# A change to a kernel

A Trainium2 kernel in Tile. Each change is traced through the code before it is run; then its result is given, and at the end why.

## The inputs

From the reference program:

~~~python
D_MODEL = 1024
BATCH = 1
SEQ = 256
DEPTH = 1
DEC_BATCH = 1
DEC_SEQ = 1024
PAST_LEN = 128
F32 = jnp.float32
RMS_EPS = 1e-6
N_MEM = 256
MLA_HEADS = 8
MLA_NOPE = 64
MLA_ROPE = 32
MLA_QK = MLA_NOPE + MLA_ROPE
MLA_V = 64
Q_LORA = 384
KV_LORA = 256
ROPE_THETA = 10000.0
Q_BLOCK = 128
RW_HEADS = 8
RW_HEAD = 64
RW_DIM = RW_HEADS * RW_HEAD
DECAY_LORA = 64
AAA_LORA = 64
GATE_LORA = 128
RW_COLS = 3 * RW_DIM + 2 * DECAY_LORA + 2 * AAA_LORA + GATE_LORA
LNX_EPS = 64e-5
X_HEADS = 4
X_HEAD = 128
X_DIM = X_HEADS * X_HEAD
N_BRANCH = 3
MLA_COLS = Q_LORA + KV_LORA + MLA_ROPE
IN_COLS = MLA_COLS + RW_COLS + X_DIM + N_BRANCH * D_MODEL
D_FF = 2816
kernel_name = 'hybrid_mla_rwkv7_memxattn_convffn_encoder'
~~~

The reference program's inputs, by name, type and shape:

~~~text
x_prompt: float32 [1, 256, 1024]
x_sample: float32 [1, 1024, 1024]
mem_prompt: float32 [1, 256, 1024]
mem_sample: float32 [1, 256, 1024]
norm_mix_g: float32 [1, 1024]
w_in: float32 [1, 1024, 6176]
q_norm_g: float32 [1, 384]
w_uq: float32 [1, 384, 768]
kv_norm_g: float32 [1, 256]
w_ukv: float32 [1, 256, 1024]
mla_qn_g: float32 [1, 96]
mla_kn_g: float32 [1, 96]
w_o_a: float32 [1, 512, 1024]
mu_prev: float32 [1, 1920]
mu_next: float32 [1, 1920]
w0_f: float32 [1, 512]
w2_f: float32 [1, 64, 512]
a0_f: float32 [1, 512]
a2_f: float32 [1, 64, 512]
w0_b: float32 [1, 512]
w2_b: float32 [1, 64, 512]
a0_b: float32 [1, 512]
a2_b: float32 [1, 64, 512]
g2: float32 [1, 128, 512]
k_k: float32 [1, 512]
k_a: float32 [1, 512]
r_k: float32 [1, 8, 64]
lnx_g: float32 [1, 512]
lnx_b: float32 [1, 512]
w_o_b: float32 [1, 512, 1024]
mem_norm_g: float32 [1, 1024]
w_mkv: float32 [1, 1024, 1024]
x_qn_g: float32 [1, 128]
x_kn_g: float32 [1, 128]
w_o_c: float32 [1, 512, 1024]
w_out: float32 [1, 1024, 1024]
norm_ffn_g: float32 [1, 1024]
w_up: float32 [1, 1024, 5632]
conv_w: float32 [1, 3, 2816]
conv_b: float32 [1, 2816]
w_down: float32 [1, 2816, 1024]
~~~

## The kernel

This version passes the check below. Parts that the changes do not touch are left out, as marked.

~~~python
import itertools
import numpy as np
import concourse.bass as bass
import concourse.tile as tile
from concourse import mybir
F32 = mybir.dt.float32
F32R = mybir.dt.float32r
AF = mybir.ActivationFunctionType
ALU = mybir.AluOpType
AX = mybir.AxisListType
PSUM = bass.MemoryType.PSUM
DRAM = bass.MemoryType.DRAM
D = 1024
NS, NP = 1024, 256
T = NS + NP
NT = T // 128
# ... lines 17 to 21 left out
C = 64
# ... lines 23 to 26 left out
def _vec_layout():
    at = 0
    for name, n in [
        ("g_mix", 8), ("g_ffn", 8), ("g_q", 3), ("g_kv", 2), ("g_mem", 8), ("mu_p", 15), ("mu_n", 15),
        ("k_k", 4), ("k_a", 4), ("r_k", 4),
        ("lnx_g", 4), ("lnx_b", 4), ("cw0", NF), ("cw1", NF), ("cw2", NF), ("cb", NF),
        ("x_qn", 1), ("x_kn", 1), ("qn", 1), ("kn", 1), ("kn2", 1),
        ("b_lora", 16),
    ]:
        VEC[name] = (at, n)
        at += n
# ... lines 38 to 45 stand in the diff
    def mark(self, name, after=0.0):
        self.at[name] = self.now + after
    def when(self, name, after=0.0):
        return self.at[name] + after if name in self.at else None
    def run(self, lanes):
        need = {x: next(x, None) for x in lanes}
        while any(need.values()):
            ready = []
            for n, x in enumerate(lanes):
                t = need[x][1]() if need[x] else None
                if t is not None:
# ... lines 57 to 68 stand in the diff
class Kern:
    AHEAD = 8
    LOOK = 3
    RW = [12, 13, 0, 1, 14, 11, 8, 9, 4, 5, 6, 7, 3, 10, 2]
    SEG = [(1, 1), (3, 2), (1, 0), (1, 0), (2, 3), (5, 1), (2, 2)]
    FG = [2] + [3] * 6 + [2]
    def __init__(self, tc, io):
        self.tc, self.nc, self.io = tc, tc.nc, io
    def pool(self, name, bufs=1, space=None, side=None):
        kw = {}
        if space is not None:
            kw["space"] = space
        if side is not None:
            kw["side"] = side
        if space is not DRAM:
            kw["reuse_waits"] = "tile"
        return self.tc.tile_pool(name=name, bufs=bufs, **kw)
    def vec(self, name, j=0):
        a, n = VEC[name]
        return self.vt[:, a + j : a + j + 1]
    def split(self, x, hi, lo, eh="act", el="pool"):
        nc = self.nc
        if eh == "act":
            nc.scalar.copy(out=hi, in_=x)
        else:
            nc.vector.tensor_copy(out=hi, in_=x)
        (nc.gpsimd if el == "pool" else nc.vector).tensor_sub(out=lo, in0=x, in1=hi.bitcast(F32))
    def mm3(self, ps, lh, ll, rh, rl, first, last):
        mm = self.nc.tensor.matmul
        mm(ps, lhsT=lh, rhs=rh, start=first, stop=False)
        mm(ps, lhsT=ll, rhs=rh, start=False, stop=False)
        mm(ps, lhsT=lh, rhs=rl, start=False, stop=last)
    def load_w(self, pool, src, shape, tag, eh="act", el="pool", bufs=2, sbufs=2, fpool=None):
        f = (fpool or pool).tile(shape, F32, tag=tag + "f", name=tag + "f", bufs=sbufs)
        self.nc.sync.dma_start(out=f, in_=src)
        h = pool.tile(shape, F32R, tag=tag + "h", name=tag + "h", bufs=bufs)
        l = pool.tile(shape, F32R, tag=tag + "l", name=tag + "l", bufs=bufs)
        self.split(f, h, l, eh, el)
        return h, l
    def rstd_cols(self, pool, ss, n, inv, eps, tag, mx=None):
        nc = self.nc
        ms = pool.tile([128, n], F32, tag=tag + "ms", name=tag + "ms", bufs=2)
        if mx is None:
# ... lines 112 to 117 left out
    def setup(self, cpool, dpool):
        nc, io = self.nc, self.io
# ... lines 120 to 145 left out
        self.bon = cpool.tile([128, NT, 2, 8], F32, name="bon")
        for name, shape in [
            ("rk", [4, NT, 128, 3, 128]), ("lora", [2, 128, T]),
            ("vS", [2, NT, 128, 4, 64]), ("g7T", [4, 128, T]), ("gT", [24, 128, T]),
            ("qT", [8, 96, T]), ("kaT", [8, 96, T]), ("vA", [NT, 128, 512]), ("xqT", [4, 128, T]),
            ("mkT", [4, 128, 512]), ("mvS", [4, 128, 512]),
            ("den", [12, T]), ("rden", [12, T]),
            ("yS", [2, NT, 128, 512]), ("oaT", [4, 128, T]), ("obT", [4, 128, T]), ("ocT", [4, 128, T]),
# ... lines 154 to 156 left out
    def tok_sum(self, pt, sq, cn, K=128, w=1):
        st = pt.tile([128, 512], F32, tag="tr", name="nst")
        for i in range(cn // 128):
            rhs = self.ones[:K] if w == 1 else self.blk2
            self.nc.tensor.matmul(
                st[:, w * i : w * i + w], lhsT=sq[:K, i * 128 : (i + 1) * 128], rhs=rhs, start=True, stop=True
            )
        return st
# ... lines 165 to 180 left out
    def parts(self, p, x, cn, K=128):
        hi = p.tile([128, 512], F32R, tag="sqh", name="sqh", bufs=2)
        lo = p.tile([128, 512], F32R, tag="sql", name="sql", bufs=2)
        self.split(x[:K, :cn], hi[:K, :cn], lo[:K, :cn])
        return hi, lo
    def col_sum(self, parts, cn, K=128, ones=None):
        st = self.pt.tile([128, 512], F32, tag="tr", name="nst")
        ones = self.onesr if ones is None else ones
        for z, x in enumerate(parts):
            self.nc.tensor.matmul(st[:, :cn], lhsT=ones[:K], rhs=x[:K, :cn], start=z == 0, stop=z == 1)
        return st[:, :cn]
# ... lines 192 to 221 left out
    def scaled_split(self, x, g, hi, lo):
        nc = self.nc
        nc.scalar.activation(out=hi, in_=x, func=AF.Copy, scale=g)
        nc.vector.scalar_tensor_tensor(out=lo, in0=x, scalar=g, in1=hi.bitcast(F32), op0=ALU.mult, op1=ALU.subtract)
# ... lines 226 to 239 left out
    def w4(self, src):
        if not self.wr:
            self.w4_load()
        name, w = self.wr.pop()
        assert name == src, (name, src)
# ... lines 245 to 247 left out
    def w4_load(self):
        name, m = src = self.wq.pop(0)
        h = self.wp.tile([128, 8, 128], F32R, tag="w4h", name="w4h", bufs=2)
        l = self.wp.tile([128, 8, 128], F32R, tag="w4l", name="w4l", bufs=2)
        for k in (0, 4):
            f = self.wp.tile([128, 4, 128], F32, tag="w4f", name="w4f", bufs=2)
            self.nc.sync.dma_start(out=f, in_=self.io[name][m][:, k : k + 4, :])
            self.split(f, h[:, k : k + 4, :], l[:, k : k + 4, :])
        self.wr.append((src, (h, l)))
    def w4_order(self):
        tok, gt, rw = (lambda m: ("w_tok", m)), iter(range(24)), iter(self.RW)
        g = lambda n: [("w_g", m) for m in itertools.islice(gt, n)]
# ... lines 260 to 263 left out
    def start(self, job):
        self.tick()
        if job is not None:
            self.jobs.append(job)
            self.step(job)
    def step(self, job):
        try:
            next(job)
# ... lines 272 to 276 left out
    def drain(self):
        while self.jobs:
            self.tick()
    def proj(self, src, evac):
        self.projs([self.w4(src)], [evac])
# ... lines 282 to 284 left out
    def projs_(self, ws, evacs):
        for ci, (c0, cn) in enumerate(CH):
# ... lines 287 to 291 left out
    def phase1(self):
        nc, io = self.nc, self.io
        with self.pool("psA", space=PSUM, bufs=4) as pp, self.pool("psT", space=PSUM, bufs=4) as pt:
# ... lines 295 to 305 left out
            next(self.att)
# ... lines 307 to 312 left out
    def norm1(self, p, ci, w=None):
        nc, io = self.nc, self.io
        c0, cn = CH[ci]
        hh, hl = self.h[ci]
# ... lines 317 to 352 left out
        nc, io = self.nc, self.io
        wq = [p.tile([128, 8, 512], F32R, tag=f"m{x}", name=f"xq{x}") for x in "hl"]
# ... lines 355 to 365 left out
        ps = [self.pp.tile([128, 512], F32, tag="mm", name="proj") for h in range(4)]
# ... lines 367 to 381 left out
        for ci in (1, 2):
# ... lines 383 to 392 left out
        nc, io = self.nc, self.io
# ... lines 394 to 424 left out
        nc, io = self.nc, self.io
# ... lines 426 to 428 left out
        ps = self.pt.tile([128, 512], F32, tag="tr", name="tr")
# ... lines 430 to 435 left out
        nc, io = self.nc, self.io
# ... lines 437 to 477 left out
    def latent(self, p, m0, n, gain, stats):
# ... lines 479 to 494 left out
        def job():
            for ci, (c0, cn) in enumerate(CH):
                x = self.parts(p, acc[ci], cn)
                yield
                st = self.col_sum(x, cn)
# ... lines 500 to 513 left out
        self.jobs.append(job)
        self.step(job)
        return hi, lo
    def kv_stats(self, p, ci, lms, r2, t, kro):
# ... lines 518 to 530 left out
        st = self.pt.tile([128, 512], F32, tag="tr", name="skv")
        n = cn // 128
        for i in range(n):
            nc.tensor.matmul(
                st[:, i : i + 1], lhsT=y[0:1, i * 128 : (i + 1) * 128], rhs=self.ones[0:1], start=True, stop=True
            )
        nc.vector.tensor_copy(out=self.skv[:, i0 : i0 + n], in_=st[:, :n])
    def rope_table(self, p, src, gain):
        tab = p.tile([128, NS], F32, tag="rtab", name="rtab", bufs=1)
        self.nc.sync.dma_start(out=tab, in_=src)
        self.nc.vector.tensor_scalar(out=tab, in0=tab, scalar1=self.vec(gain), scalar2=None, op0=ALU.mult)
        return tab
    def q_head(self, p, h, cq):
        nc, io = self.nc, self.io
        if h == 0:
            self.qtab = self.rope_table(p, io["rope_tab"], "qn")
        w = self.load_w(p, io["w_uq"][h], [128, 3, 128], "uw", sbufs=1)
# ... lines 548 to 552 left out
    def q_out(self, p, ps, h, c0, cn):
        nc, io = self.nc, self.io
# ... lines 555 to 565 left out
        st = self.col_sum(x, cn, 96)
        nc.vector.scalar_tensor_tensor(
            out=st, in0=st, scalar=4.0 / EPS, in1=self.fb[:, c0 : c0 + cn], op0=ALU.mult, op1=ALU.add
        )
        yield from self.rsq(sq[0:96, :cn], st[0:96], zs[0:96, :cn], EPS / 384)
        nc.vector.tensor_mul(out=z[0:96, :cn], in0=z[0:96, :cn], in1=sq[0:96, :cn])
        nc.sync.dma_start(out=io["qT"][h][:, c0 : c0 + cn], in_=z[0:96, :cn])
    def k_rope(self, p):
        nc, io = self.nc, self.io
        tab = self.rope_table(p, io["rope_tab"], "kn")
        kro = p.tile([128, T], F32, tag="acth2", name="kro")[0:32]
        def evac(ps, ci, c0, cn):
# ... lines 578 to 587 left out
            st = self.col_sum(x, cn, 32)
            nc.scalar.mul(out=self.fb[:, c0 : c0 + cn], in_=st, mul=1.0 / 96)
        self.proj(("w_tok", 5), evac)
        return kro
    def k_pair(self, p, j, ckv, kro):
        nc, io = self.nc, self.io
        w = self.load_w(p, io["w_ukn"][j], [128, 2, 128], "uw", sbufs=1)
# ... lines 595 to 599 left out
    def k_out(self, p, ps, j, kro, c0, cn):
        nc, io = self.nc, self.io
# ... lines 602 to 606 left out
        nc.vector.tensor_scalar(out=z[:, :cn], in0=ps[:, :cn], scalar1=self.vec("kn2"), scalar2=None, op0=ALU.mult)
        yield
        st = self.col_sum(x, cn, ones=self.blkr)
        nc.vector.scalar_tensor_tensor(
            out=st, in0=st, scalar=1.0 / 96, in1=self.fb[:, cs], op0=ALU.mult, op1=ALU.add
        )
        tmp = p.tile([128, 512], F32, tag="qzs", name="tmp", bufs=2)
        yield from self.rsq(sq[:, :cn], st, tmp[:, :cn])
# ... lines 615 to 621 left out
    def v_half(self, p, a, ckv, skv):
        nc, io = self.nc, self.io
        fs = slice(a * 256, a * 256 + 256)
        w = [self.load_w(p, io["w_uv"][:, k, fs], [128, 256], "uw", sbufs=1) for k in range(2)]
# ... lines 626 to 636 left out
    def rw_tile(self, p, m):
        nc, io = self.nc, self.io
# ... lines 639 to 644 left out
        yield from self.projs_([self.w4(("w_rw", m))], [evac])
        job = self.rw_mix(p, m, raw)
        self.jobs.append(job)
        self.step(job)
    def rw_mix(self, p, m, raw):
# ... lines 650 to 652 left out
        for nm, o in (("mu_p", 0), ("mu_n", 2)):
            nc.vector.scalar_tensor_tensor(
                out=x, in0=raw[:, o : o + 1281], scalar=self.vec(nm, m), in1=x, op0=ALU.mult, op1=ALU.add
            )
        yield from self.rw_out(p, m, x, self.g2)
    def put_T(self, dst, x):
        self.nc.sync.dma_start(out=dst[:, 0:NS], in_=x[:, 0:NS])
        self.nc.sync.dma_start(out=dst[:, NS:T], in_=x[:, NS + 1 : T + 1])
    def put_rk(self, j, n, rows, x, gap):
        dst = self.io["rk"][j].rearrange("i p n t -> p i n t")
# ... lines 663 to 667 left out
    def rw_out(self, p, m, x, g2):
        nc, io = self.nc, self.io
        def at(c):
# ... lines 671 to 673 left out
        elif m < 8:
# ... lines 675 to 677 left out
            kk = p.tile([128, T], F32, tag="kko", name="kko", bufs=2)
            for c0, cn in CH:
                xc = x[:, at(c0) : at(c0) + cn]
                sq = p.tile([128, 512], F32, tag="nsq", name="nsq", bufs=3)
                nc.scalar.activation(out=sq[:, :cn], in_=xc, func=AF.Square, scale=self.vec("k_k", j))
                y = self.parts(p, sq, cn)
                yield
                st = self.col_sum(y, cn, ones=self.blkr)
                nc.vector.tensor_scalar(out=st, in0=st, scalar1=1e-24, scalar2=None, op0=ALU.max)
                tmp = p.tile([128, 512], F32, tag="qzs", name="tmp", bufs=2)
                yield from self.rsq(sq[:, :cn], st, tmp[:, :cn])
                nc.vector.scalar_tensor_tensor(
                    out=kk[:, c0 : c0 + cn], in0=xc, scalar=self.vec("k_k", j), in1=sq[:, :cn],
# ... lines 691 to 694 left out
        elif m < 12:
# ... lines 696 to 698 left out
            for c0, cn in CH:
                n, i0 = cn // 128, c0 // 128
                ps = self.pt.tile([128, 512], F32, tag="tr", name="vt")
                for q in range(n):
                    o = at(c0) + q * 128
# ... lines 704 to 709 left out
        elif m < 14:
# ... lines 711 to 714 left out
        else:
            self.ln_exp(nc.scalar.activation(out=x, in_=x, func=AF.Tanh, scale=0.5))
            nc.vector.tensor_scalar(out=x, in0=x, scalar1=0.5, scalar2=0.5, op0=ALU.mult, op1=ALU.add)
            for j in range(4):
                yield
                go = p.tile([128, T], F32, tag="kko", name="g7o", bufs=2)
                for c0, cn in CH:
                    ps = self.pt.tile([128, 512], F32, tag="tr", name="g7")
                    nc.tensor.matmul(
                        ps[:, :cn], lhsT=g2[:, j * 128 : (j + 1) * 128], rhs=x[:, at(c0) : at(c0) + cn],
                        start=True, stop=True,
                    )
                    nc.scalar.copy(out=go[:, c0 : c0 + cn], in_=ps[:, :cn])
                nc.sync.dma_start(out=io["g7T"][j], in_=go)
    def gate(self, *args, **kw):
        for x in self.gate_(*args, **kw):
            pass
        return x
    def gate_(self, p, pp, tag, m, ci, gtag, gb, keep=False, w=None):
        nc, io = self.nc, self.io
        c0, cn = CH[ci]
        if w is None:
            w = self.w4(("w_g", m)) if ci == 2 else self.load_w(self.wp, io["w_g"][m], [128, 8, 128], "w4", sbufs=2)
        ps = pp.tile([128, 512], F32, tag=tag, name="gt")
        for _ in self.gemm_(w, self.h[ci], 8, ps[:, :cn]):
            yield cn * 3.6 / 1024
        go = p.tile([128, cn], F32, tag=gtag, name="go", bufs=gb)
        nc.vector.tensor_mul(out=go[:, :cn], in0=ps[:, :cn], in1=self.rbc1[ci])
        if keep:
            nc.scalar.activation(out=go[:, :cn], in_=go[:, :cn], func=AF.Tanh, scale=0.5)
        else:
            nc.sync.dma_start(out=io["gT"][m][:, c0 : c0 + cn], in_=go[:, :cn])
        yield go
    def gates_x(self, ci, k, x):
        self.nc.sync.dma_start(
# ... lines 750 to 766 stand in the diff
            w = None
    def neg_max(self, p, pp, tag, qh, kh, keys, w, put):
        nc = self.nc
        parts = [(a, min(512, keys[1] - a)) for a in range(keys[0], keys[1], 512)]
        np_ = len(parts)
        m2 = p.tile([128, 4, 2], F32, tag="m2", name="m2", bufs=4)
        for n in range(w):
            for z, (a, kn) in enumerate(parts):
# ... lines 775 to 786 left out
        for dst, src in zip(put, (nh, nl)):
            nc.sync.dma_start(out=dst.bitcast(F32), in_=src[:, :w].bitcast(F32))
    def recips(self, lo, hi):
        nc, io = self.nc, self.io
        n = (hi - lo) * T // 128
# ... lines 792 to 795 left out
    def attention(self, pm, tag):
        nc, io = self.nc, self.io
        with self.pool("att", side="right") as p:
            kb = [p.tile([128, 2 * T], F32R, name=f"akb{i}") for i in range(2)]
            for t in kb:
                nc.vector.memset(t[96:97, :T].bitcast(F32), 1.0)
                nc.vector.memset(t[96:97, T:].bitcast(F32), 0.0)
# ... lines 803 to 806 left out
            def load(src, th, tl):
# ... lines 808 to 810 left out
                self.split(f[:n, :cn], th, tl, "act", "pool")
            def keys(h):
                return kb[h % 2][:, :T], kb[h % 2][:, T:]
# ... lines 814 to 819 left out
            def queries():
                return [p.tile([128, 512], F32R, tag=f"aq{x}", name=f"aq{x}", bufs=self.LOOK + 1) for x in "hl"]
            def ahead(h, ci):
# ... lines 823 to 833 left out
                nxt.append((qh, ql))
                yield
                ks = (0, NS) if c0 < NS else (NS, T)
# ... lines 837 to 839 left out
            def x_ahead(h, ci):
# ... lines 841 to 850 left out
                nxt.append((qh, ql, nm, self.onesr[r : r + 2]))
# ... lines 852 to 863 left out
            pm, tag, po = self.pa, "at", self.po
# ... lines 865 to 871 left out
            def product(ot, out, cn, lhsT, rhs, start, stop):
                if start:
                    ot.append(po.tile([128, 512], F32, tag="ao", name="ao"))
# ... lines 875 to 887 left out
            def den_c(pf, h, c0, cn):
                dt = pm.tile([128, 512], F32, tag="at", name="dn")
# ... lines 890 to 893 left out
            for x, h, ci in items[:24]:
                qh, ql = nxt.pop(0)
# ... lines 896 to 899 left out
                more = next(aheads, iter(()))
                for n, kt in enumerate(kts):
                    ps = pm.tile([128, 512], F32, tag="at", name="st")
# ... lines 903 to 907 left out
                    if n == 0:
                        next(more, None)
                    e = 64 * (h % 2)
                    args = ot, slice(0, 65), cn, v1[:, kt, e : e + 65], pf[:, :cn], kt == kts[0], kt == kts[-1]
                    late.append([1, lambda args=args: product(*args)])
                    if kt == kts[-1]:
                        late.append([1, lambda args=(ot, h, c0, cn): put_a(*args)])
                    next(more, None)
# ... lines 916 to 918 left out
            while late:
                unit()
            self.recips(0, 8)
            for x, h, ci in items[24:]:
                qh, ql, nm, one = nxt.pop(0)
# ... lines 924 to 928 left out
                more = next(aheads, iter(()))
                for kt in kts:
                    ps = pm.tile([128, 512], F32, tag="at", name="st")
# ... lines 932 to 936 left out
                    pfs.append(pf)
                    unit()
                    if kt == kts[0]:
                        next(more, None)
                    args = ot, slice(0, 128), cn, v[:, kt, :], pf[:, :cn], kt == kts[0], kt == kts[-1]
                    late.append([1, lambda args=args: product(*args)])
                    if kt == kts[-1]:
                        late.append([1, lambda args=(ot, h, c0, cn): put_c(*args)])
                        late.append([1, lambda a=pfs[0][:, :cn], b=pfs[1][:, :cn]: nc.gpsimd.tensor_add(out=a, in0=a, in1=b)])
                        late.append([2, lambda args=(pfs[0], h, c0, cn): den_c(*args)])
                    for _ in range(2):
                        next(more, None)
                    yield cn * 4.4 / 1024
                for _ in more:
                    pass
            while late:
                unit()
        self.recips(8, 12)
# ... lines 955 to 963 stand in the diff
        nc, io = self.nc, self.io
        self.rec = p.tile([128, 8 * T // 128], F32, name="rec")
        self.masks = p.tile([128, 2, 4, C], F32, name="masks")
        nc.sync.dma_start(out=self.masks, in_=io["masks"])
        aux = p.tile([128, 132], F32, name="aux")
        nc.sync.dma_start(out=aux, in_=io["aux"])
        self.xm, self.qm, self.id64 = aux[:, 0:2], aux[:, 2:4], aux[:, 4:68]
        self.n1m = aux[:, 68:132].rearrange("p (y t) -> p y t", y=2)
        self.rk2 = p.tile([128, 4, 2], F32, name="rk2")
        a, _ = VEC["r_k"]
        nc.vector.tensor_mul(
            out=self.rk2, in0=self.vt[:, a : a + 4].unsqueeze(2).to_broadcast([128, 4, 2]),
# ... lines 976 to 1010 left out
    def rwkv_load(self, p, z):
        nc, io = self.nc, self.io
        gr = {"z": z, "lt": self.lt[z % 2]}
        for nm, n in (("agr", 3), ("g43", 2), ("bkt", 2)):
            gr[nm] = [p.tile([128, 4, n, C], F32, tag=nm, name=nm, bufs=self.AHEAD) for j in range(4)]
        gr["dblk"] = p.tile([128, 16, 32], F32, tag="dblk", name="dblk", bufs=1)
        gr["lo"] = p.tile([128, 16, 32], F32, tag="loff", name="loff", bufs=2)
        gr["wc"] = p.tile([128, 16], F32, tag="wc", name="wc", bufs=2)
        for d, i in enumerate(self.tiles_of(z)):
            nc.sync.dma_start(out=gr["lt"][:, d, :], in_=io["lora"][d][:, i * 128 : (i + 1) * 128])
        gr["W"] = [self.rwkv_v(p, z, 0)]
        return gr
    def rwkv_v(self, p, z, step):
        W = p.tile([128, 8, 2, C], F32, tag="W", name="W", bufs=3)
        for d, i in enumerate(self.tiles_of(z)):
            rows = slice(64 * (step ^ d), 64 * (step ^ d) + 64)
            for e in range(2):
                self.nc.sync.dma_start(
                    out=W[64 * (1 - e) : 64 * (1 - e) + 64, 4 * d : 4 * d + 4, e, :], in_=self.io["vS"][e][i][rows]
# ... lines 1030 to 1053 stand in the diff
        HS = (slice(0, 64), slice(64, 128))
        sd = self.sd
        od.mark("s")
        for z, step in itertools.product(range(NT), range(2)):
            yield "ch", lambda: max(od.when(f"i{z}"), od.when("s")) if f"i{z}" in od.at else None
            gr = self.gr[z]
            wc, agr, g43, bkt = (gr[n] for n in ("wc", "agr", "g43", "bkt"))
# ... lines 1061 to 1063 left out
            W = gr["W"][step]
# ... lines 1065 to 1067 left out
            v_.tensor_copy(out=W[HS[1], :, 1, :], in_=sd[HS[1], :, 1, :])
            c1 = pc.tile([128, 8, C], F32, tag="ch", name="ch1")
# ... lines 1070 to 1076 left out
            a_.mul(out=xs, in_=c1, mul=-1.0)
            yp = py.tile([128, 4, 2, C], F32, tag="yp", name="yp")
# ... lines 1079 to 1090 left out
            od.pe(2.1, "ch", 0.3)
            t = od.now
            yield "ch", lambda: t + 0.3
            c1 = pc.tile([128, 8, C], F32, tag="ch", name="ch2")
# ... lines 1095 to 1100 left out
            v_.tensor_copy(out=W[HS[0], :, 0, :], in_=c1[HS[0]])
            a_.copy(out=W[HS[1], :, 1, :], in_=c1[HS[1]])
            od.pe(1.1, "ch", 1.3)
            t = od.now
            yield "ch", lambda: t + 1.3
            c2 = pc.tile([128, 8, C], F32, tag="ch", name="ch3")
# ... lines 1107 to 1112 left out
            for e in range(2):
                v_.tensor_add(out=sd[HS[e], :, e, :], in0=sw[HS[e]], in1=c2[HS[e]])
# ... lines 1115 to 1122 left out
            a_.copy(out=ys, in_=yp.rearrange("p j e f -> p (j e f)"))
            for d, i in enumerate(self.tiles_of(z)):
                nc.sync.dma_start(out=io["yS"][d][i][64 * (step ^ d) : 64 * (step ^ d) + 64], in_=ys[HS[d]])
            od.pe(2.0, "ch", 1.0)
            od.mark("s", 2.0)
            if step == 0:
# ... lines 1129 to 1147 stand in the diff
            a_.activation(
                out=self.dcols(u, 0)[:, d], in_=ps[0][:, d, :].rearrange("p (c s) -> p c s", s=C), func=AF.Tanh, scale=0.5,
                bias=self.lb[:, 0, d, j : j + 1],
            )
        for d in range(2):
            a_.activation(
                out=ta[:, 128 * d : 128 * d + 128], in_=ps[1][:, d, :], func=AF.Tanh, scale=0.5,
                bias=self.lb[:, 1, d, j : j + 1],
            )
        v_.tensor_scalar(out=self.dcols(u, 0), in0=self.dcols(u, 0), scalar1=1.0, scalar2=None, op0=ALU.add)
        for cols, st in ((slice(0, 130), 1), (slice(DB, DB + 130), -1)):
            v_.tensor_tensor_scan(
                out=cum[:, cols][:, ::st], data0=self.cmask[:, cols][:, ::st], data1=u[:, cols][:, ::st], initial=0.0,
                op0=ALU.mult, op1=ALU.add,
            )
        E = p.tile([128, DW], F32, tag="E", name="E", bufs=2)
        Ei = p.tile([128, 256], F32, tag="Ei", name="Ei", bufs=2)
        a_.activation(out=E, in_=cum, func=AF.Exp, scale=-0.5 * DECAY)
        a_.activation(
            out=Ei.rearrange("p (d c s) -> p d c s", d=2, c=2), in_=self.dcols(cum, 0), func=AF.Exp, scale=0.5 * DECAY
        )
# ... lines 1169 to 1174 stand in the diff
        v_, g_, a_ = nc.vector, nc.gpsimd, nc.scalar
        HS = (slice(0, 64), slice(64, 128))
        us = 4 * j
        rk, ta, E, Ei = st
        r, kx = rk[:, 0, :], rk[:, 1:3, :]
        z, lo, dblk, wc = (gr[n] for n in ("z", "lo", "dblk", "wc"))
        agr, g43, bkt = (gr[n][j] for n in ("agr", "g43", "bkt"))
# ... lines 1182 to 1192 left out
        v_.tensor_mul(out=x, in0=x, in1=kx)
        v_.tensor_mul(out=av[:, :, :, 1, :], in0=dc(r), in1=self.dcols(E, 0))
        bk = p.tile([128, 4, 2, C], F32, tag="bk", name="bk", bufs=1)
        v_.tensor_mul(
# ... lines 1197 to 1200 left out
        g_.tensor_mul(
            out=bh.rearrange("p c e s -> p c (e s)"), in0=bk.rearrange("p c e s -> p c (e s)"),
            in1=wc[:, us : us + 4].unsqueeze(2).to_broadcast([128, 4, 2 * C]),
# ... lines 1204 to 1207 left out
        ps = [pr.tile([128, 4, 2, C], F32, tag="pr", name="gram") for e in range(2)]
# ... lines 1209 to 1214 left out
        for e in range(2):
            oh, ia, ir = HS[1 - e], e, 1 - e
            v_.tensor_mul(out=g43[:, :, e, :], in0=ps[e][:, :, ir, :], in1=self.masks[:, 1])
            v_.tensor_mul(out=agr[oh, :, 2 * e, :], in0=ps[e][oh, :, ia, :], in1=self.masks[oh, 0])
            for q in range(2):
                zr = slice(64 * e + 32 * q, 64 * e + 32 * q + 32)
                ts = slice(32 * q, 32 * q + 32)
                a_.copy(out=dblk[zr, us : us + 2, :], in_=ps[e][zr, 0:2, ia, ts])
                a_.copy(
                    out=lo[zr, us + 2 * q : us + 2 * q + 2, :],
                    in_=ps[e][zr, 2 * q : 2 * q + 2, ia, 32 * (1 - q) : 32 * (1 - q) + 32],
                )
        self.od.pe(1.2, "pr", 2.7)
# ... lines 1228 to 1234 stand in the diff
                nc.tensor.matmul(gb[h, c, :], lhsT=agr[h, 2 + c, 2 * e, :], rhs=bk[h, 2 + c, e, :], start=True, stop=True)
        for q in range(4):
            for e in range(2):
                nc.tensor.transpose(
                    ps[e][:, q * C : q * C + C], bh[HS[e], q, :, :].rearrange("p a b -> p (a b)"), self.ident[HS[e], HS[e]]
                )
        for e in range(2):
            for q in range(2):
                zr = slice(64 * e + 32 * q, 64 * e + 32 * q + 32)
# ... lines 1244 to 1253 stand in the diff
            nn = yield from self.rwkv_blocks(p, pr, self.gr[z])
            yield from self.rwkv_beside(p, pc, self.gr[z], nn)
            self.od.mark(f"i{z}", 0.9)
    def rwkv_blocks(self, p, pr, gr):
        nc = self.nc
        v_, g_, a_, dblk = nc.vector, nc.gpsimd, nc.scalar, gr["dblk"]
        Tt = self.Tt[gr["z"] % 2]
        HS = (slice(0, 64), slice(64, 128))
        R = p.tile([128, 16, 32], F32, tag="i1", name="R", bufs=1)
        v_.transpose(out=R, in_=dblk.rearrange("p u (x t) -> p t x u", x=2))
        LX = p.tile([128, 2, 16, 16], F32, tag="i2", name="LX", bufs=1)
        L, X = LX[:, 0], LX[:, 1]
        v_.tensor_scalar(out=L, in0=R[:, :, 16:32], scalar1=self.xm[:, 1:2], scalar2=None, op0=ALU.mult)
        v_.scalar_tensor_tensor(out=L, in0=R[:, :, 0:16], scalar=self.xm[:, 0:1], in1=L, op0=ALU.mult, op1=ALU.add)
# ... lines 1268 to 1270 left out
        for s in range(15):
            ni, w = 15 - s, s + 1
            tv = tm[:, : ni * w].rearrange("p (a b) -> p a b", b=w)
            v_.tensor_mul(
# ... lines 1275 to 1277 left out
            v_.tensor_sub(out=X[:, s + 1 : 16, 0:w], in0=X[:, s + 1 : 16, 0:w], in1=tv)
        Xp = p.tile([128, 16, 2, 16], F32, tag="i1", name="Xp", bufs=1)
        v_.tensor_mul(
# ... lines 1281 to 1284 left out
        v_.transpose(out=P1.rearrange("p u (x t) -> p t x u", x=2), in_=Xp)
        nn = p.tile([128, 16, 64], F32, tag="nn", name="nn", bufs=1)
        od, HZ = self.od, (slice(0, 8), slice(8, 16))
        t0 = od.now
        def wide(x, us, m, tag, name):
            t = p.tile([128, 8, 64], F32, tag=tag, name=name, bufs=1)
            g_.tensor_mul(
                out=t.rearrange("p u (y t) -> p u y t", y=2), in0=x[:, us, :].unsqueeze(2).to_broadcast([128, 8, 2, 32]),
# ... lines 1293 to 1295 left out
        def products(lh, rh, name, hold):
            ps = pr.tile([128, 8, 64], F32, tag="pr", name=name)
# ... lines 1298 to 1300 left out
            od.pe(1.0, "pr", hold)
            return ps
        def put(ps, us, d):
            for x, to in ((d, Tt), (1 - d, nn)):
                to, ps_ = (y.rearrange("p (j d c) s -> p j d c s", d=2, c=2)[:, :, x] for y in (to[:, us], ps))
                a_.copy(out=to, in_=ps_)
        N1 = [wide(dblk, us, self.n1m.unsqueeze(1), f"ia{z}", "N1") for z, us in enumerate(HZ)]
        P1w, P2w = [], []
        for z, us in enumerate(HZ):
            P1w.append(wide(P1, us, self.qm.unsqueeze(1).unsqueeze(3), ("i2", "ib")[z], "P1w"))
        for z in range(2):
            P2w.append(p.tile([128, 8, 64], F32, tag=("i1", "ic")[z], name="P2w", bufs=1))
            v_.transpose(out=P2w[z], in_=P1w[z])
        yield "pr", lambda: t0 + 20.0
        ps = [products(N1[z], P2w[z], "pn1", 1.8) for z in range(2)]
        B1 = []
        for z in range(2):
            B1.append(p.tile([128, 8, 64], F32, tag=f"ia{z}", name="B1", bufs=1))
            v_.scalar_tensor_tensor(
# ... lines 1320 to 1322 left out
        for z, us in enumerate(HZ):
            t1 = od.now
            yield "pr", lambda: t1 + 1.8
            put(products(B1[z], P1w[z], "i32", 1.2), us, 0)
            put(products(P1w[z], B1[z], "i32t", 1.4), us, 1)
        return nn
    def rwkv_beside(self, p, pc, gr, nn):
        nc = self.nc
        v_, a_ = nc.vector, nc.scalar
        lo, Tt = gr["lo"], self.Tt[gr["z"] % 2]
# ... lines 1333 to 1339 left out
        od = self.od
        t0 = od.now
        yield "ch", lambda: t0 + 1.5
        ps = pc.tile([128, 16, 32], F32, tag="ch", name="dp")
# ... lines 1344 to 1349 left out
        od.pe(1.8, "ch", 1.2)
        t1 = od.now
        for e, d, a, b, qs in parts:
            if e == 0:
                a_.mul(out=half(pn[b], d), in_=half(ps[b], d), mul=-1.0)
            else:
                v_.tensor_scalar(out=half(pn[b], d), in0=half(ps[b], d), scalar1=-1.0, scalar2=None, op0=ALU.mult)
        yield "ch", lambda: t1 + 1.2
        ps = pc.tile([128, 16, 32], F32, tag="ch", name="dd")
# ... lines 1359 to 1364 left out
        od.pe(1.8, "ch", 1.2)
        for e, d, a, b, qs in parts:
# ... lines 1367 to 1369 left out
            else:
                v_.tensor_copy(out=out, in_=x)
    def rwkv_out(self, p, pr, i):
        nc, io = self.nc, self.io
        v_, g_, a_ = nc.vector, nc.gpsimd, nc.scalar
# ... lines 1375 to 1382 left out
        zb = self.tiles_of(i)[1]
        v_.tensor_add(out=bt, in0=self.bon[:, i, 0, :], in1=self.bon[:, zb, 1, :])
        def bc(t):
            return t.unsqueeze(2).to_broadcast([128, 8, 64])
        v_.tensor_add(out=y, in0=y, in1=y2)
        g_.tensor_mul(out=vt, in0=vt, in1=bc(bt))
        v_.tensor_add(out=y, in0=y, in1=vt)
        mu = p.tile([128, 8], F32, tag="mu", name="mu", bufs=2)
        v_.reduce_sum(out=mu, in_=y, axis=AX.X)
        v_.tensor_scalar(out=mu, in0=mu, scalar1=1.0 / 64, scalar2=None, op0=ALU.mult)
# ... lines 1393 to 1395 left out
        v_.reduce_sum(out=vr, in_=vt, axis=AX.X)
        rs = self.rstd_cols(p, vr, 8, 1.0 / 64, 64e-5, "ln")
        v_.tensor_mul(out=y, in0=y, in1=bc(rs))
        ps = pr.tile([128, 4, 128], F32, tag="mp", name="yt")
# ... lines 1400 to 1406 left out
        for j in range(4):
            a_.activation(
                out=ob[:, j, :], in_=ps[:, j, :], func=AF.Identity, scale=self.vec("lnx_g", j), bias=self.vec("lnx_b", j)
# ... lines 1410 to 1412 left out
    def merge_in(self, p, br, src, fs, bufs):
        nc, io = self.nc, self.io
        for f in fs:
            oh = p.tile([128, T], F32R, tag="moh", name="moh", bufs=bufs)
            ol = p.tile([128, T], F32R, tag="mol", name="mol", bufs=bufs)
            for ci in (1, 2, 0):
# ... lines 1419 to 1430 left out
                self.split(t[:, :cn], oh[:, cs], ol[:, cs], "act", "dve" if ci == 1 else "pool")
            yield oh, ol
    def merge_w(self, p, br, m):
        return self.load_w(p, self.io["w_o"][br][m], [128, 4, 128], "wo", sbufs=1)
    def merge(self, p, br, m, ci, w, o, merged, parts, pp, g=None):
        nc, io = self.nc, self.io
        c0, cn = CH[ci]
        cs = slice(c0, c0 + cn)
        if g is None:
            g = p.tile([128, 512], F32, tag="mg", name="mg", bufs=5 if br == 1 else 3)
            nc.sync.dma_start(out=g[:, :cn], in_=io["gT"][br * 8 + m][:, cs])
            nc.scalar.activation(out=g[:, :cn], in_=g[:, :cn], func=AF.Tanh, scale=0.5)
        ps = pp.tile([128, 512], F32, tag="mp", name="mg_ps")
# ... lines 1444 to 1450 left out
        elif br == 1:
            nc.gpsimd.tensor_add(out=t, in0=mc, in1=t)
            hi, lo = parts[ci][0][:, m, :], parts[ci][1][:, m, :]
            nc.scalar.activation(out=hi, in_=t, func=AF.Copy, scale=0.5)
            nc.vector.scalar_tensor_tensor(
                out=lo, in0=t, scalar=0.5, in1=hi.bitcast(F32), op0=ALU.mult, op1=ALU.subtract
            )
    def merges(self, gp, ro, mg, pp, merged):
# ... lines 1459 to 1471 stand in the diff
                self.merge(mg, 0, m, ci, w, o, merged, None, pp)
# ... lines 1473 to 1483 stand in the diff
        for m in range(8):
            if m == 4:
                yield
            w = self.merge_w(mg, 2, m)
# ... lines 1488 to 1494 stand in the diff
        self.rbc = p.tile([128, T], F32, name="rbc")
        acc = [p.tile([128, cn], F32, name=f"nacc{ci}") for ci, (c0, cn) in enumerate(CH)]
        for m in range(8):
            w = self.load_w(self.wu, io["w_out"][m], [128, 8, 128], "wu", sbufs=1)
            for ci, (c0, cn) in enumerate(CH):
# ... lines 1500 to 1503 left out
                hh, hl = h2[ci]
# ... lines 1505 to 1512 left out
                for k in range(8 if m == 7 else 0):
                    gk = self.vec("g_ffn", k)
                    nc.scalar.activation(out=hh[:, k, :], in_=x1[:, k, cs], func=AF.Copy, scale=gk)
                    nc.vector.scalar_tensor_tensor(
                        out=hl[:, k, :], in0=x1[:, k, cs], scalar=gk, in1=hh[:, k, :].bitcast(F32),
# ... lines 1518 to 1520 left out
    def out_stats(self, p, pp, acc, ci):
# ... lines 1522 to 1524 left out
        st = self.tok_sum(pp, acc, cn)
        ms = self.small(p, n, "fms")
        nc.vector.tensor_scalar(out=ms, in0=st[:, :n], scalar1=1.0 / D, scalar2=EPS, op0=ALU.mult, op1=ALU.add)
# ... lines 1528 to 1533 left out
    def ffn(self, p, x1, h2, pp, stats):
        nc, io = self.nc, self.io
        f0 = 0
        for nf in self.FG:
            ah = [p.tile([128, FG, cn], F32R, tag=f"ah{ci}", name=f"ah{ci}", bufs=1) for ci, (c0, cn) in enumerate(CH)]
            al = [p.tile([128, FG, cn], F32R, tag=f"al{ci}", name=f"al{ci}", bufs=1) for ci, (c0, cn) in enumerate(CH)]
            for q in range(nf):
                self.ffn_up(p, f0 + q, q, h2, ah, al, pp, stats if f0 + q == 0 else None)
            for m in range(8):
# ... lines 1543 to 1548 left out
                self.split(f[:, :nf, :], wh[:, :nf, :], wl[:, :nf, :])
                for ci, (c0, cn) in enumerate(CH):
# ... lines 1551 to 1560 left out
    def ffn_up(self, p, f, q, h2, ah, al, pp, stats):
        nc, io = self.nc, self.io
# ... lines 1563 to 1573 left out
        def conv():
            c = p.tile([128, 1281], F32, tag="fc", name="fc", bufs=1)
            nc.scalar.activation(
                out=c, in_=raw[:, 1:1282], func=AF.Identity, scale=self.vec("cw1", f), bias=self.vec("cb", f)
            )
            for nm, o in (("cw0", 0), ("cw2", 2)):
                nc.vector.scalar_tensor_tensor(
                    out=c, in0=raw[:, o : o + 1281], scalar=self.vec(nm, f), in1=c, op0=ALU.mult, op1=ALU.add
# ... lines 1582 to 1584 left out
        def value(c, ci, ps):
# ... lines 1586 to 1590 left out
            self.split(cv, ah[ci][:, q, :], al[ci][:, q, :], "act", "pool")
        w = self.load_w(self.wu, io["w_up"][2 * f], [128, 8, 128], "wu", sbufs=1)
        if stats is None:
# ... lines 1594 to 1596 left out
            w = self.load_w(self.wu, io["w_up"][2 * f + 1], [128, 8, 128], "wu", sbufs=1)
# ... lines 1598 to 1600 left out
        ps = [up(w, 0), up(w, 1)]
        next(stats[0])
        ps.append(up(w, 2))
        next(stats[1])
        next(stats[0])
        scale(0, ps[0])
        w = self.load_w(self.wu, io["w_up"][2 * f + 1], [128, 8, 128], "wu", sbufs=1)
        pv = [up(w, 0)]
        next(stats[2])
        next(stats[1])
        scale(1, ps[1])
        pv.append(up(w, 1))
        next(stats[2])
        scale(2, ps[2])
        c = conv()
        pv.append(up(w, 2))
        for ci in range(3):
            value(c, ci, pv[ci])
    def build(self):
        with self.pool("const") as cp, self.pool("scr", space=DRAM) as dp:
# ... lines 1621 to 1623 left out
            wctx = self.pool("w4")
            self.wp = wctx.__enter__()
            with self.pool("h") as hp:
                self.rbc1 = [
                    (rb if ci < 2 else self.wp).tile([128, cn], F32, name=f"rbc{ci}") for ci, (c0, cn) in enumerate(CH)
                ]
                self.h = [
                    tuple((hp if ci < 2 else self.wp).tile([128, 8, cn], F32R, name=f"h{x}{ci}") for x in "hl")
                    for ci, (c0, cn) in enumerate(CH)
# ... lines 1633 to 1636 left out
    def phase2(self, rctx):
        io = self.io
        pools = []
        def left(name):
            c = self.pool(name)
            pools.append(c)
            return c.__enter__()
        def close():
            pools.pop().__exit__(None, None, None)
# ... lines 1646 to 1648 left out
        with self.pool("pat", space=PSUM, bufs=3) as pa:
            with self.pool("pch", space=PSUM, bufs=1) as pc, self.pool("ppy", space=PSUM, bufs=1) as py, \
                    self.pool("ppr", space=PSUM, bufs=2) as pr, self.pool("pao", space=PSUM, bufs=1) as po:
                ctx = []
                def fill():
                    yield from self.att
# ... lines 1655 to 1661 stand in the diff
            ro, mg = left("ro"), left("mgac")
            with self.pool("pmg", space=PSUM, bufs=5) as pm:
                rest = self.merges(gp, ro, mg, pm, x1)
                next(rest)
                gctx.__exit__(None, None, None)
                rctx.__exit__(None, None, None)
# ... lines 1668 to 1675 left out
                hp = left("h2")
                h2 = [
                    (hp.tile([128, 8, cn], F32R, name=f"h2h{ci}"), hp.tile([128, 8, cn], F32R, name=f"h2l{ci}"))
                    for ci, (c0, cn) in enumerate(CH)
                ]
                self.wu = left("wu")
# ... lines 1682 to 1699 left out
def _cols(v):
    return v.reshape(-1, 128).T
def layout(inp):
# ... lines 1703 to 1705 left out
    a["xT"] = _kt(np.concatenate([f["x_sample"][0], f["x_prompt"][0]], 0).T)
    a["memT"] = _kt(np.concatenate([f["mem_sample"][0], f["mem_prompt"][0]], 0).T)
# ... lines 1708 to 1713 left out
    a["w_g"] = _mt(w_in[:, o[5] : o[6]])
# ... lines 1715 to 1727 left out
    vec = {
        "g_mix": _cols(g["norm_mix_g"]), "g_ffn": _cols(g["norm_ffn_g"]), "g_q": _cols(g["q_norm_g"]),
# ... lines 1730 to 1738 left out
    a["vecs"] = np.concatenate([vec[n] for n in VEC], 1)
# ... lines 1740 to 1742 left out
    tab = np.concatenate([np.ones((NS, 64)), cos, cos, -sin, sin], 1).T
# ... lines 1744 to 1757 left out
def kernel(**inputs):
# ... lines 1759 to 1762 left out
    io = {}
    for name, arr in arrays.items():
        io[name] = nc.dram_tensor("in_" + name, arr.shape, F32, kind="ExternalInput").ap()
    io["yT"] = nc.dram_tensor("out_yT", (128, 8, T), F32, kind="ExternalOutput").ap()
# ... lines 1767 to 1769 left out
    y = np.asarray(r.results[0]["out_yT"]).transpose(1, 0, 2).reshape(D, T)
    y = np.ascontiguousarray(y.T)
    return y[NS:][None].copy(), y[:NS][None].copy()
~~~

## The check

Each version is built for the chip and then run in the instruction-level simulator with its race detector on. The run must end, and the outputs must be finite and agree with the reference within bounds. A version can fail by a data race, a semaphore race, a deadlock, NaN or inf, wrong values, a read of memory that it has not written, or a refusal by the build. The simulator fills memory that was never written with NaN and refuses most reads of bytes that still belong to an earlier tile. Tile gives a tile its slot at its first write; tiles of one tag take their slots in the order in which the code first writes them, while other ready work may be reordered; a deadlock over slots is found when the kernel is built.

## Change 1, to the kernel above

~~~diff
--- before.py
+++ after.py
@@ -38,8 +38,8 @@
     return at
 NV = _vec_layout()
 class Order:
-    def __init__(self, fill):
-        self.now, self.fill, self.free, self.at = 0.0, fill, {}, {}
+    def __init__(self, fill, spare):
+        self.now, self.fill, self.spare, self.free, self.at, self.pause = 0.0, fill, spare, {}, {}, 0.0
     def pe(self, us, bank, hold):
         self.now += us
         self.free[bank] = self.now + hold
@@ -57,12 +57,19 @@
                     ready.append((max(t, self.free.get(need[x][0], 0.0)), n, x))
             t, _, x = min(ready, default=(1e9, 0, None), key=lambda r: (max(r[0], self.now), r[1]))
             if t > self.now:
-                us = next(self.fill, None)
-                if us is not None:
-                    self.now += us
+                if self.pause <= self.now:
+                    us = next(self.fill, None) or next(self.spare, None)
+                    if us is not None:
+                        self.now += max(us, 0.0)
+                        self.pause = self.now - min(us, 0.0)
+                        continue
+                    assert x is not None, self.at
+                    self.now = t
+                elif self.pause < t:
+                    self.now = self.pause
                     continue
-                assert x is not None, self.at
-                self.now = t
+                else:
+                    self.now = t
             need[x] = next(x, None)
         for _ in self.fill:
             pass
@@ -750,17 +757,30 @@
             out=x.rearrange("p (k t) -> p k t", k=2), in_=self.io["xT"][:, k : k + 2, CH[ci][0] : CH[ci][0] + 512]
         )
         return x[:, :512], x[:, 512:]
-    def gates(self, p, pp):
-        nc = self.nc
-        self.wp = p
-        hh, hl = self.h[0] = self.h[1] = tuple(p.tile([128, 8, 512], F32R, name=f"gh{x}") for x in "hl")
-        w = self.load_w(p, self.io["w_g"][0], [128, 8, 128], "w4", sbufs=2)
+    def gates_h(self, p, ci):
         for k in range(8):
             if k % 2 == 0:
                 x = p.tile([128, 8, 128], F32, tag="w4f", name="gx", bufs=2).rearrange("p k m -> p (k m)")
-                x = self.gates_x(1, k, x)
-            nc.scalar.mul(out=x[k % 2], in_=x[k % 2], mul=self.vec("g_mix", k))
-            self.split(x[k % 2], hh[:, k, :], hl[:, k, :])
+                x = self.gates_x(ci, k, x)
+            self.scaled_split(x[k % 2], self.vec("g_mix", k), self.h[0][0][:, k, :], self.h[0][1][:, k, :])
+    def spare(self, ctx, pp):
+        self.gates_h(ctx[1], 0)
+        self.mid = False
+        yield -8.0
+        while self.g0:
+            self.mid = True
+            for x in self.gate_(ctx[1], pp, "at", self.g0.pop(0), 0, "go", 3):
+                if isinstance(x, float):
+                    yield x
+            self.mid = False
+            yield 512 * 2.4 / 1024
+    def gates(self, p, pp):
+        self.wp = p
+        self.g0 = [*range(16, 24), *range(8, 16)]
+        self.h[0] = self.h[1] = tuple(p.tile([128, 8, 512], F32R, name=f"gh{x}") for x in "hl")
+        w = self.load_w(p, self.io["w_g"][0], [128, 8, 128], "w4", sbufs=2)
+        self.gates_h(p, 1)
+        yield -10.0
         for m in range(24):
             for x in self.gate_(p, pp, "at", m, 1, "go", 3, w=w):
                 yield x if isinstance(x, float) else 512 * 2.4 / 1024
@@ -955,9 +975,9 @@
     @staticmethod
     def tiles_of(z):
         return (z, 7 - z) if z < 8 else (z, 17 - z)
-    def rwkv(self, p, pc, py, pr, fill):
+    def rwkv(self, p, pc, py, pr, fill, spare):
         self.rwkv_consts(p)
-        self.od, self.gr = Order(fill), {}
+        self.od, self.gr = Order(fill, spare), {}
         with self.tc.manual_schedule(engines={mybir.EngineType.PE}):
             self.od.run([self.rwkv_chain(p, pc, py), self.rwkv_inverse(p, pr, pc), self.rwkv_pairs(p, pr)])
     def rwkv_consts(self, p):
@@ -1030,24 +1050,29 @@
                 )
         return W
     def rwkv_pairs(self, p, pr):
-        od, st = self.od, {}
+        od, st, bonus = self.od, {}, []
         for n in range(4 * NT + 1):
             z, j = divmod(n, 4)
             if z < NT:
                 yield "pr", lambda: 0.0 if z < 2 else od.when(f"c{z - 2}")
                 if j == 0:
                     self.gr[z] = self.rwkv_load(p, z)
-                st[n] = self.rwkv_decay(p, pr, self.gr[z], j)
-                od.pe(0.7, "pr", 2.2)
+                st[n] = self.rwkv_decay(p, pr, self.gr[z], j, bonus.pop(0) if bonus else None)
+                od.pe(1.2, "pr", 2.2)
                 od.mark("e", 7.0)
             if n > 0:
                 z, j = divmod(n - 1, 4)
                 t = od.when("b", 3.0) or od.when("e")
+                bonus.append((n - 1, st[n - 1][0][:, 0, :]))
                 for _ in self.rwkv_prep(p, pr, self.gr[z], j, st.pop(n - 1)):
                     yield "pr", lambda: t
                 od.mark("b")
                 if j == 3:
                     od.mark(f"p{z}", 1.2)
+        for x in bonus:
+            yield "pr", lambda: od.when("b", 2.0)
+            self.rwkv_bonus(pr.tile([128, 260], F32, tag="pr", name="bon"), *x)()
+            od.pe(0.6, "pr", 0.5)
     def rwkv_chain(self, p, pc, py):
         nc, io, od = self.nc, self.io, self.od
         v_, g_, a_ = nc.vector, nc.gpsimd, nc.scalar
@@ -1129,19 +1154,29 @@
                 gr["W"].append(self.rwkv_v(p, z, 1))
             else:
                 od.mark(f"c{z}")
-    def rwkv_decay(self, p, pr, gr, j):
+    def rwkv_bonus(self, ps, n, r):
+        z, j = divmod(n, 4)
+        bonp = ps[:, 256:260].rearrange("p (d e) -> p d e", d=2)
+        for d in range(2):
+            self.nc.tensor.matmul(
+                bonp[:, d, :], lhsT=r[:, d * 128 : (d + 1) * 128], rhs=self.rk2[:, j, :], start=True, stop=True
+            )
+        return lambda: self.nc.vector.tensor_copy(out=self.bon[:, z, :, 2 * j : 2 * j + 2], in_=bonp)
+    def rwkv_decay(self, p, pr, gr, j, bonus):
         nc, io = self.nc, self.io
         v_, a_ = nc.vector, nc.scalar
         z, wc, lt = (gr[n] for n in ("z", "wc", "lt"))
-        x = p.tile([128, 3, 256], F32, tag="rk", name="rk", bufs=2)
-        for d, i in enumerate(self.tiles_of(z)):
-            nc.sync.dma_start(out=x[:, :, d * 128 : (d + 1) * 128], in_=io["rk"][j][i])
         wj = slice(j * 128, (j + 1) * 128)
-        ps = [pr.tile([128, 2, 128], F32, tag="pr", name="zz") for q in range(2)]
+        zz = [pr.tile([128, 260], F32, tag="pr", name="zz") for q in range(2)]
+        ps = [x[:, :256].rearrange("p (d t) -> p d t", d=2) for x in zz]
         for d in range(2):
             for q in range(2):
                 h = slice(64 * q, 64 * q + 64)
                 nc.tensor.matmul(ps[q][:, d, :], lhsT=self.wlora[h, d, wj], rhs=lt[h, d, :], start=True, stop=True)
+        put = self.rwkv_bonus(zz[1], *bonus) if bonus else None
+        x = p.tile([128, 3, 256], F32, tag="rk", name="rk", bufs=2)
+        for d, i in enumerate(self.tiles_of(z)):
+            nc.sync.dma_start(out=x[:, :, d * 128 : (d + 1) * 128], in_=io["rk"][j][i])
         u, cum = self.u, self.cum
         ta = p.tile([128, 256], F32, tag="ta", name="ta", bufs=2)
         for d in range(2):
@@ -1169,6 +1204,8 @@
         q = DB - 64
         last = E[:, 64 : 64 + 2 * q].rearrange("p (d q) -> p d q", q=q)[:, :, 0:66:65]
         v_.tensor_copy(out=wc[:, 4 * j : 4 * j + 4].rearrange("p (d c) -> p d c", d=2), in_=last)
+        if put:
+            put()
         return x, ta, E, Ei
     def rwkv_prep(self, p, pr, gr, j, st):
         nc = self.nc
@@ -1228,7 +1265,6 @@
         yield
         ps = [pr.tile([128, 512], F32, tag="pr", name="bkt") for e in range(2)]
         gb = ps[0][:, 256 : 256 + 2 * C].rearrange("p (c s) -> p c s", s=C)
-        bonp = ps[1][:, 256:260].rearrange("p (d e) -> p d e", d=2)
         for c in range(2):
             for e in range(2):
                 h = HS[e]
@@ -1244,10 +1280,7 @@
                 a_.copy(out=dblk[zr, us + 2 : us + 4, :], in_=gb[zr, :, 32 * q : 32 * q + 32])
         for e in range(2):
             a_.copy(out=bkt[:, :, e, :], in_=ps[e][:, : 4 * C].rearrange("p (q s) -> p q s", s=C))
-        for d in range(2):
-            nc.tensor.matmul(bonp[:, d, :], lhsT=r[:, d * 128 : (d + 1) * 128], rhs=self.rk2[:, j, :], start=True, stop=True)
-        v_.tensor_copy(out=self.bon[:, z, :, 2 * j : 2 * j + 2], in_=bonp)
-        self.od.pe(1.2, "pr", 2.0)
+        self.od.pe(0.8, "pr", 2.0)
     def rwkv_inverse(self, p, pr, pc):
         for z in range(NT):
             yield "pr", lambda: self.od.when(f"p{z}")
@@ -1459,13 +1492,10 @@
         io = self.io
         def gate(m, keep=False):
             return self.gate(gp, pp, "mp", m, 0, "go", 3, keep)
-        x = []
-        for k in range(0, 8, 2):
-            t = "moh" if k < 4 else "mol"
-            x += self.gates_x(0, k, mg.tile([128, T], F32, tag=t, name="gx", bufs=6)[:, :1024])
+        def gate0():
+            if self.g0:
+                gate(self.g0.pop(0))
         o = list(self.merge_in(mg, 0, io["oaT"], range(4), 6))
-        for k in range(8):
-            self.scaled_split(x[k], self.vec("g_mix", k), self.h[0][0][:, k, :], self.h[0][1][:, k, :])
         for m in range(8):
             w = self.merge_w(mg, 0, m)
             for ci in (1, 2):
@@ -1473,11 +1503,11 @@
             self.rwkv_out(ro, pp, m)
             g = gate(m, True)
             self.merge(mg, 0, m, 0, w, o, merged, None, pp, g)
-            gate(16 + m)
+            gate0()
             if m == 3:
                 oc = list(self.merge_in(mg, 2, io["ocT"], range(2), 6))
         for m in range(4):
-            gate(8 + m)
+            gate0()
         oc += self.merge_in(mg, 2, io["ocT"], range(2, 4), 6)
         self.rwkv_out(ro, pp, 8)
         self.rwkv_out(ro, pp, 9)
@@ -1488,7 +1518,7 @@
             for ci in (1, 2):
                 self.merge(mg, 2, m, ci, w, oc, merged, None, pp)
             if m < 4:
-                gate(12 + m)
+                gate0()
             self.merge(mg, 2, m, 0, w, oc, merged, None, pp)
     def out_proj(self, p, x1, h2, pp):
         nc, io = self.nc, self.io
@@ -1655,7 +1685,10 @@
                     ctx.extend(right("gt"))
                     yield from self.gates(ctx[1], pa)
                 self.pa, self.po = pa, po
-                self.rwkv(left("rwk"), pc, py, pr, fill())
+                spare = self.spare(ctx, pa)
+                self.rwkv(left("rwk"), pc, py, pr, fill(), spare)
+                while self.mid:
+                    next(spare)
             gctx, gp = ctx
             close()
             x1 = left("x1").tile([128, 8, T], F32, name="x1")
~~~

### Trace

1. Hunks in diff order.
 - `Order` gains `spare` and `pause`; no memory.
 - `Order.run` takes from `fill`, then `spare`; a negative yield sets a pause.
 - `gates` is split into `gates_h(p, ci)` and `spare`, with `self.g0` and `self.mid`. It touches the tiles `ghh`/`ghl`, tags "w4f", "w4h", "w4l", "go" and PSUM tag "at".
 - `rwkv` passes `spare` on.
 - `rwkv_pairs` keeps a list `bonus` and adds a tail with a "pr" tile.
 - `rwkv_decay` computes the bonus in columns 256:260 of `zz[1]`; `rk` is allocated later, and `put()` runs at the end.
 - `rwkv_prep` loses the bonus matmuls and copy.
 - `merges` loses its `gx` staging in "moh"/"mol"; fixed gate numbers become `gate0()`.
 - `phase2` creates `spare` and finishes a half-done gate.

2. `Order.run` arithmetic. Start: `pause = 0.0`, so the first time `t > self.now`, `self.pause <= self.now` holds and one unit of fill is taken. A positive `us`, say 1.8, gives `now += 1.8` and `pause = now - min(1.8, 0.0) = now`, so filling stays open. For `us = -10.0`, `now` is unchanged and `pause = now + 10`. Next trip: if a lane's `t` is below `pause`, the last `else` sets `now = t` and the lane advances. Otherwise `now = pause`, then `continue`. With `x` None, `t` is 1e9, so time goes to `pause` and fill resumes. Every branch advances time, consumes a yield or advances a lane, so there is no endless loop. Could `or` discard a fill value? Only 0.0 or None would be discarded; the printed yields are multiples of `cn`, -10.0 and -8.0, all truthy.

3. `spare` reads `ctx[1]`, and `ctx` is empty when `self.spare(ctx, pa)` is called. The body of a generator runs only at the first `next`, which follows exhaustion of `fill`. By then `ctx.extend(right("gt"))` has run and `gates` has set `self.g0`, `self.h[0]` and `self.wp`. The names exist.

4. Overwrite of `h[0]`: `self.h[0] = self.h[1]` is one pair of tiles. `gates_h(ctx[1], 0)` overwrites it after all 24 gates of `ci` 1 have been traced, because `fill` is exhausted. The write-after-read against their matmuls is tracked by Tile. `scaled_split` writes `hi` as Copy of x·g and `lo = x*g - hi`, for each k 0..7, all 512 columns. `x` is loaded for k = 0, 2, 4, 6 by `gates_x(ci, k, x)` and both halves are used. Both `ci` 0 and 1 have 512 columns. It closes on "k % 2 == 0" covering k and k+1.

5. Half-done gates. `self.g0.pop(0)` and `mid = True` come before the first float yield; the final `go` is not a float, so it is not yielded, and `mid = False` precedes the next yield. `while self.mid: next(spare)` therefore ends at that yield, with no StopIteration. `pa` is still open, since the loop stands beside the call of `rwkv`, before `close()`.

6. Could `spare` never start? Then `self.mid` has no printed assignment and `h[0]` would keep `ci` 1 data. This depends on whether `fill` runs out before the lanes do. The lanes: 40 pairs. Each one has "pr" occupancy of about 1.2+2.2, 1.2+2.7 and 0.8+2.0, close to 10 µs, so about 400 µs. Ten inverses share "pr" with several holds each, and each waits `t0 + 20.0`. The chain has 20 steps of several more µs each. That is well over 500 µs of modelled time, of which PE work takes perhaps 330. The fill: 24 gates of roughly 5 µs is about 120, plus the pause, plus attention, whose per-unit yield is left out in part. The sum cannot be closed exactly from the printed lines. The pause values and the `while self.mid` handling fit a schedule in which fill ends early, but that is no proof. A risk remains open.

7. Gate order. `g0 = [16..23, 8..15]`. In `merges` the first loop pops at most eight, then four, then four: 16 in all, guarded by `if self.g0`. Each of 16..23 is gone by the end of the first loop at the latest, before `merge(mg, 2, ...)` reads `gT[16 + m]`. Gates 8..15 are popped by m = 3 of the branch 2 loop, where 12..15 were computed before. If spare ran ahead they are earlier. Gates 0..7 still use `gate(m, True)`, with `h[0]` holding `ci` 0. `rbc1[0]` is the matching scale. Closed.

8. Removed staging in `merges`: "moh"/"mol" are now written only by `merge_in`, at most six buffers as before. `oh`/`ol` do not depend on the removed tiles.

9. Bonus bookkeeping. n=0: decay without bonus. n=1: the list is empty at decay, then pair 0 is appended and prep(0) runs. n=2: decay pops pair 0, then 1 is appended. Middle, n=20: pops 18, appends 19. n=39: pops 37, appends 38. n=40: no decay, appends 39. The tail handles 38 and 39. All 40 pairs fill `bon[:, z, :, 2j:2j+2]`, z = n//4, j = n%4, so no column stays unwritten before `rwkv_out`.

10. Lifetime of `r`. "rk" has bufs=2. At decay n the bonus reads pair n-2, whose slot tile n will take. The new code places `x = p.tile(... tag="rk" ...)` and its DMA after `self.rwkv_bonus(zz[1], *bonus)`. So that read is traced before the first write of tile n, and the slot's release waits for it. At n=2: tile 0 in slot 0, tile 1 in slot 1, bonus reads slot 0, then the DMA of tile 2 takes slot 0. In the tail, tiles 38 and 39 are both live and no later tile exists. Does prep still see the right `r`? Any in-place change of `r` happens inside prep, finished before the bonus, as the old bonus stood at prep's end. Closed by the slot's release, which waits for that read.

11. Deadlock over that order? PE is in code order: zz(n), bonus(n-2), gram. zz needs two "pr" slots, released by evacuations of earlier tiles. The bonus needs the outcome of prep(n-2), traced earlier. The DMA of rk(n) waits on the bonus; prep(n) comes later. `put()` waits on the bonus matmul and on ACT's reads of the same bank of `zz[1]`, all earlier code. Each dependency points to earlier code, so no cycle.

12. PSUM in `zz[1]`: [128, 260] fp32 is 1040 bytes, within a bank. Columns 0:256 hold decay, 256:260 the bonus. Each matmul has `start=True, stop=True`. The Trainium skill's PSUM page says `first_mm` clears bits and not data over the bank, and no group here accumulates later, so the decay columns survive. ACT reads columns 0:256 and DVE reads 256:260; Tile's bank tracking, per the language rules, orders engines on one bank of a tensor.

13. Row tiles: zz q=1 uses rows 64:128, and the bonus uses all 128 rows into the same bank. The Trainium skill's PSUM page warns of writes from different row tiles of one tiling mode. Here the full-height matmul needs the rows the K=64 matmul occupies, and the TensorE page says matmuls start and end in program order. The two are not disjoint row tiles running side by side.

14. Operands: lhsT `r[:, d*128:...]` is [128,128] fp32 and rhs `rk2[:, j, :]` is [128,2] fp32. Output [128,2] in PSUM; copied by VectorE to SBUF, fp32. In the tail only 256:260 is written and only that is read. In prep, `ps[1]` is now read only in its first 256 columns, written by the transposes. No unwritten bytes.

15. Weighing. Memory, slots, values and PE order close. The open point is step 6, whether `spare` starts at all; the modelled times make it likely. The riskiest new access is the late read of `r`, closed by the release of the "rk" slot, which waits for that read. The forecast is a pass.

Verdict before the run: it passes the check (chance of passing: 83 in 100).

### Result

The version passed the check.

## Why change 1 passed

A near version produced NaN or inf:

~~~text
NonfiniteError: s_gT_88 has 65536 nan elements, 100%
~~~

From that version to this one:

~~~diff
--- before.py
+++ after.py
@@ -766,8 +766,13 @@
     def spare(self, ctx, pp):
         self.gates_h(ctx[1], 0)
+        self.mid = False
         yield -8.0
         while self.g0:
+            self.mid = True
             for x in self.gate_(ctx[1], pp, "at", self.g0.pop(0), 0, "go", 3):
-                yield x if isinstance(x, float) else 512 * 2.4 / 1024
+                if isinstance(x, float):
+                    yield x
+            self.mid = False
+            yield 512 * 2.4 / 1024
     def gates(self, p, pp):
         self.wp = p
@@ -1681,5 +1686,8 @@
                     yield from self.gates(ctx[1], pa)
                 self.pa, self.po = pa, po
-                self.rwkv(left("rwk"), pc, py, pr, fill(), self.spare(ctx, pa))
+                spare = self.spare(ctx, pa)
+                self.rwkv(left("rwk"), pc, py, pr, fill(), spare)
+                while self.mid:
+                    next(spare)
             gctx, gp = ctx
             close()
~~~

The easiest place to break is a gate that `spare` has begun when the lanes run out. `self.g0.pop(0)` removes the gate's number from the list as its first PE units are handed out. `Order.run` drains only `fill` at its end (`for _ in self.fill: pass`), never `spare`. A gate suspended in the middle of `gate_` would then not reach `nc.sync.dma_start(out=io["gT"][m][:, c0 : c0 + cn], in_=go[:, :cn])`. `gate0()` would not supply it either, because its number has left `self.g0`.

The near version did exactly this. Its message says `s_gT_88 has 65536 nan elements, 100%`. 65536 is 128 × 512: most likely one gate's block for the first 512 tokens, never stored and so NaN, as the check fills unwritten memory. The message does not print which m it was.

The passing version sets `self.mid = True` before the pop and `self.mid = False` after the gate's generator ends; every yield inside the gate comes while it is True, and the yield after the gate comes while it is False. After `self.rwkv(...)`, `while self.mid: next(spare)` finishes the open gate while `pa` and `gp` are still open. A gate not begun stays in `g0` for `gate0()`. The rule comes from the code: a number popped must be stored or left in the list.

On a chip. No chip run of this version is shown, and a pass in the simulator leaves that open.

The trace in hindsight. The forecast was right. Step 5 decided it: it traced `mid` from the pop to the last yield and the closing `while`, though it did not say what would be lost without it.

Step 7's words "12..15 were computed before" are loosely put, but the old lines `gate(16 + m)` for eight m, `gate(8 + m)` for four m and `gate(12 + m)` for four m in the branch 2 loop bear out its count of 16.

Step 6 left open whether `spare` starts at all, on yields in left-out lines. The near version's lost block shows that there `spare` ran and stopped inside a gate; the pass agrees with it starting here too.

Steps 10 and 11, on the `rk` slot and PE order, are borne out by the build and the pass in the simulator only.

To carry over. When work is handed out from a generator that the scheduler may abandon, check that an item taken off its list is either finished after the scheduler returns or still on the list for the later consumer.
